# A change to a kernel

A Trainium2 kernel in raw Bass. Each change is traced through the code before it is run; then its result is given, and at the end why.

## The inputs

From the reference program:

~~~python
D_MODEL = 1024
BATCH = 1
SEQ = 1024
DEPTH = 1
DEC_BATCH = 8
DEC_SEQ = 16
PAST_LEN = 128
CHUNK = 64
WINDOW = 128
W_CHUNKS = WINDOW // CHUNK
HEAD_DIM = 64
N_HEADS = D_MODEL // HEAD_DIM
N_KV_HEADS = 4
GROUP = N_HEADS // N_KV_HEADS
Q_DIM = N_HEADS * HEAD_DIM
KV_DIM = N_KV_HEADS * HEAD_DIM
D_CONV = D_MODEL
CONV_W = 3
D_FF = ((8 * D_MODEL // 3 + 255) // 256) * 256
EPS = 1e-6
NEG_INF = -1e30
SCALE = HEAD_DIM ** -0.5
SPLITS = list(np.cumsum([D_CONV, D_CONV, D_CONV, Q_DIM, KV_DIM, KV_DIM, D_MODEL]))
IN_COLS = 3 * D_CONV + Q_DIM + 2 * KV_DIM + 2 * D_MODEL
kernel_name = "hybrid_shortconv_swa_sink_stream_step"
_drawn_inputs = setup_inputs
def setup_inputs(seed: int = 0) -> dict:
    key = jax.random.key(seed)
    ks = jax.random.split(key, 18)
    f32 = jnp.float32
    cache_len = min(WINDOW, PAST_LEN)
    nrm = lambda k, shape, s: jax.random.normal(k, shape, f32) * s
    return {
        "x_prompt": nrm(ks[0], (BATCH, SEQ, D_MODEL), 1.0),
        "x_sample": nrm(ks[1], (DEC_BATCH, DEC_SEQ, D_MODEL), 1.0),
        "state_conv": nrm(ks[2], (DEPTH, DEC_BATCH, CONV_W - 1, D_CONV), 1.0),
        "cache_k": nrm(ks[3], (DEPTH, DEC_BATCH, cache_len, N_KV_HEADS, HEAD_DIM), 1.0),
        "cache_v": nrm(ks[4], (DEPTH, DEC_BATCH, cache_len, N_KV_HEADS, HEAD_DIM), 1.0),
        "norm_mix_w": 1.0 + nrm(ks[5], (DEPTH, D_MODEL), 0.02),
        "w_in": nrm(ks[6], (DEPTH, D_MODEL, IN_COLS), D_MODEL ** -0.5),
        "conv_w": nrm(ks[7], (DEPTH, CONV_W, D_CONV), CONV_W ** -0.5),
        "q_norm_w": 1.0 + nrm(ks[8], (DEPTH, HEAD_DIM), 0.02),
        "k_norm_w": 1.0 + nrm(ks[9], (DEPTH, HEAD_DIM), 0.02),
        "sinks": nrm(ks[10], (DEPTH, N_HEADS), 0.5),
        "w_out": nrm(ks[11], (DEPTH, D_MODEL, D_MODEL), D_MODEL ** -0.5),
        "norm_ffn_w": 1.0 + nrm(ks[12], (DEPTH, D_MODEL), 0.02),
        "w_gate": nrm(ks[13], (DEPTH, D_MODEL, D_FF), D_MODEL ** -0.5),
        "w_up": nrm(ks[14], (DEPTH, D_MODEL, D_FF), D_MODEL ** -0.5),
        "w_down": nrm(ks[15], (DEPTH, D_FF, D_MODEL), D_FF ** -0.5),
    }
def setup_inputs(seed=0):
    import zlib
    import numpy as np
    out = dict(_drawn_inputs(seed))
    spreads = {}
    factors = {'q_norm_w': 8.0, 'sinks': 64.0, 'norm_ffn_w': 4.287}
    for name, (base, spread) in spreads.items():
        noise = np.random.default_rng([zlib.crc32(name.encode()), seed]).standard_normal(out[name].shape)
        drawn = base * np.exp(spread * noise) if base else spread * noise
        out[name] = __import__('jax').numpy.asarray(drawn.astype(out[name].dtype))
    for name, factor in factors.items():
        out[name] = (out[name] * factor).astype(out[name].dtype)
    return out
~~~

## The kernel

This version passes the check below. Parts that the changes do not touch are left out, as marked.

~~~python
from contextlib import ExitStack
import numpy as np
import concourse.bass as bass
from concourse import mybir
F32, F32R, BF16 = mybir.dt.float32, mybir.dt.float32r, mybir.dt.bfloat16
ALU = mybir.AluOpType
ACT = mybir.ActivationFunctionType
AX_X = mybir.AxisListType.X
P = 128
D = 1024
SEQ = 1024
DEC_B, DEC_T = 8, 16
TOK = SEQ + DEC_B * DEC_T
NT = TOK // P
NG = 3
G = TOK // NG
KT = D // P
HD = 64
NH, NKV = D // HD, 4
NV = NKV * HD
D_FF = 2816
FC = 256
NCH = D_FF // FC
EPS = 1e-6
NEG = -1e30
# ... lines 26 to 31 left out
UW = UP0 + DEC_B * (2 + DEC_T)
# ... lines 33 to 40 left out
STEPS = 8
SLOTS = 3 * STEPS
PASSES = ((0, 0), (0, 1), (1, 0))
DU = 5
# ... lines 45 to 49 left out
TILE_COL = {0: 0, 2: P, 1: 2 * P, 3: 3 * P, 4: 0, 6: P, 8: 2 * P, 5: 3 * P, 7: 4 * P}
SECOND = (((2 * P, 0, 2 * P),), ((3 * P, 0, 2 * P), (2 * P + HD, 2 * P, HD)))
MIX = ((0, 1, 0, P), (2, 3, P, P), (4, 5, 0, P), (6, 7, P, P), (8, 8, 2 * P, HD))
# ... lines 53 to 88 left out
def build(nc, io):
    ctx = ExitStack()
    with ctx:
        def sb(name, shape, dt=F32):
            return ctx.enter_context(nc.sbuf_tensor(name, shape, dt))
        def sem(name):
            return ctx.enter_context(nc.semaphore(name))
        def overlay(name, nbytes, *groups):
            out = []
            for group in groups:
                with ExitStack() as inner:
                    out.append([inner.enter_context(nc.sbuf_tensor(n, s, d)) for n, s, d in group])
            ctx.enter_context(nc.sbuf_tensor(name, [P, nbytes // 4], F32))
            return out
        (xs, xc, [_, xc_f]) = overlay(
            "xs_space", 2 * KT * TOK * 4,
            [("x_hi", [P, KT, TOK], F32R), ("x_lo", [P, KT, TOK], F32R)],
            [("xc_hi", [P, 7, 4, 320], F32R), ("xc_lo", [P, 7, 4, 320], F32R)],
            [("xc_pad", [P, 7, 4, 320], F32), ("xc_full", [P, 7, 4, 320], F32)])
        ([O], [xn_f, wbc_f, raw_f0, raw_f1, ring_o]) = overlay(
            "o_space", KT * TOK * 4,
# ... lines 110 to 136 stand in the diff
        ([raw0, raw1, w_hi0, w_lo0, w_hi1, w_lo1], [ring_w, h_act0, h_act1], [_, _, gate0, _, gate1],
         [_, junk]) = overlay(
            "w_space", 6 * SLAB * 4,
            [("w_raw0", [P, SLAB], F32), ("w_raw1", [P, SLAB], F32), ("w_hi0", [P, SLAB], F32R), ("w_lo0", [P, SLAB], F32R),
             ("w_hi1", [P, SLAB], F32R), ("w_lo1", [P, SLAB], F32R)],
            [("ring_w", [P, 1, 2, 512], F32R), ("h_act0", [P, 2, 2, 640], F32R), ("h_act1", [P, 2, 2, 640], F32R)],
# ... lines 143 to 149 left out
        u2_f = sb("u2", [P, 320])
        ident = sb("ident", [P, P])
        ones2 = sb("ones2", [P, 2])
        ones1 = sb("ones1", [P, 1])
        tails = sb("tails", [P, KT, 2 + 2 * DEC_B])
        stT = sb("stT", [P, DEC_B, 2, KT])
        cwT = sb("cwT", [P, 3, KT])
        qnw = sb("qnw", [P, 1])
        knw = sb("knw", [P, 1])
        eps = sb("eps", [P, 1])
        sinkb = sb("sinkb", [P, NH])
        sinkS = sb("sinkS", [P, 2])
        neghalf = sb("neghalf", [P, 9])
        ss = sb("ss", [P, NT])
        sd = sb("sd", [P, NT])
# ... lines 165 to 171 stand in the diff
        tout = U[0:2 + 2 * DEC_B, 0:D]
        banks = ctx.enter_context(nc.psum_tensor("banks", [P, 8, 512], F32))
        scores = banks[:, 3:5, :].rearrange("p b (h k) -> p (b h) k", k=2 * P)
        const_in = sem("const_in")
        x_in = [sem(f"x_in{t}") for t in range(NT)]
        raw_in = [sem("raw_in0"), sem("raw_in1")]
        cache_in = [sem("cache_in0"), sem("cache_in1")]
        wbc_in = sem("wbc_in")
        consts_made = sem("consts_made")
        w_hi, w_lo = sem("w_hi_ready"), sem("w_lo_ready")
        sq_done, sd_done, rms_done, xn_ready = sem("sq_done"), sem("sd_done"), sem("rms_done"), sem("xn_ready")
        xw_ready = sem("xw_ready")
# ... lines 184 to 190 left out
        pads_done, masks_done = sem("pads_done"), sem("masks_done")
        qs_staged, sq_staged, k_step = sem("qs_staged"), sem("sq_staged"), sem("k_step")
        qk_staged, v_staged = sem("qk_staged"), sem("v_staged")
        s0_done, s0_used, rs_ready = sem("s0_done"), sem("s0_used"), sem("rs_ready")
        s1_done, s2_done, s3_done = sem("scores_done"), sem("probsT_done"), sem("pv_done")
        soft_done, exp_done, p_ready = sem("soft_done"), sem("exp_done"), sem("p_ready")
        pt_ready, o_done = sem("pt_ready"), sem("o_done")
# ... lines 198 to 220 left out
        cache_k = io["cache_k"][0].rearrange("b n h d -> b n (h d)")
        cache_v = io["cache_v"][0].rearrange("b n h d -> b n (h d)")
# ... lines 223 to 256 left out
        def mix_cols(buf, i, first, count):
            _, _, off, w = MIX[i]
# ... lines 259 to 263 left out
        def _(sp):
            def load(slab, halves_of):
                if not (isinstance(slab.n, int) and slab.n < 2):
                    sp.wait_ge(w_lo, slab.n - 1)
                for dst, src in halves_of:
                    sp.dma_start(dst, src).then_inc(raw_in[slab.slot], 16)
            def cols(slab, w, c0):
                dst = raw[slab.slot][:, :].rearrange("p (k c) -> p k c", k=KT)
                load(slab, [(dst[:, h:h + 4, :], w[:, h:h + 4, bass.ds(c0, P)]) for h in (0, 4)])
            def x_tile(t):
                sp.dma_start(X[:, t, :], xp[t] if t < NT - 1 else xsm).then_inc(x_in[t], 16)
# ... lines 275 to 279 left out
            sp.dma_start(wbc_p[:, :], io["norm_mix_w"][0].partition_broadcast(P)).then_inc(wbc_in, 16)
# ... lines 281 to 287 left out
            with sp.Fori(0, 2) as i:
                for j in range(4):
                    slab = Slab(Q_SLAB + j, 4, i)
                    dst = raw[slab.slot][:, :].rearrange("p (k s c) -> p k s c", k=KT, s=2)
                    load(slab, [(dst[:, :, h, :], w_q[:, :, bass.ds(i, 1), h, j, :].rearrange("p k a d -> p k (a d)"))
                                for h in range(2)])
            def pair_loads(i):
                for jj in range(2):
                    for c, off in enumerate((H_OFF, C_OFF, B_OFF, GC_OFF)):
                        cols(Slab(PAIR_SLAB + 4 * jj + c, 10, i), w_in, off + (2 * i + jj) * P)
                for jj in range(2):
                    cols(Slab(PAIR_SLAB + 8 + jj, 10, i), w_in, GA_OFF + (2 * i + jj) * P)
            with sp.Fori(0, 2) as i:
                pair_loads(i)
            with sp.Fori(2, 4) as i:
                pair_loads(i)
            def rows(slab, w, k0, hf):
                load(slab, [(raw[slab.slot][:, k * 512:(k + 1) * 512],
# ... lines 306 to 312 stand in the diff
            for c in range(4):
                for hf in range(2):
                    rows(Slab(OUT_SLAB + 2 * c + hf), w_out, 2 * c, hf)
            sp.wait_ge(m_lo, 4)
            sp.dma_start(wbc_f[:, :], io["norm_ffn_w"][0].partition_broadcast(P)).then_inc(wbc_in, 16)
            def raw_is_free(r):
                if r >= 2:
                    sp.wait_ge(f_lo, SLOT0[r - 1])
            def load_pair(p, c, m):
# ... lines 322 to 324 left out
                for k in range(0, KT, 2):
                    dst = raw_f[r % 2][:, k * FC:(k + 2) * FC].rearrange("p (k c) -> p k c", k=2)
                    sp.dma_start(dst, w[:, k:k + 2, c * FC:(c + 1) * FC]).then_inc(f_raw[r % 2], 16)
# ... lines 328 to 335 left out
            def store_rows(p):
                row0 = ROW0[down_unit(p, NCH - 1)]
                for hf in range(2):
                    for n, t in enumerate(PASS_TILES[p]):
                        sp.wait_ge(y_free, row0 + len(PASS_TILES[p]) * hf + n + 1)
                        dst = yp[t] if t < NT - 1 else ysm
                        sp.dma_start(dst[:, hf * 512:(hf + 1) * 512], X[:, t, hf * 512:(hf + 1) * 512]).then_inc(y_out, 16)
# ... lines 343 to 352 left out
            sp.wait_ge(y_out, 16 * 2 * NT)
        @block.gpsimd
        def _(gp):
            gp.memset(ident[:, :], 0.0).then_inc(consts_made, 1)
            gp.wait_ge(consts_made, 1)
            gp.affine_select(out=ident[:, :], in_=ident[:, :], compare_op=ALU.not_equal, fill=1.0, base=0,
                             pattern=[[-1, P]], channel_multiplier=1).then_inc(consts_made, 1)
            gp.memset(eps[:, :], EPS).then_inc(consts_made, 1)
            gp.memset(blockones[:, :], 0.0).then_inc(consts_made, 1)
# ... lines 362 to 365 left out
            for s in range(2):
                half = slice(HD * s, HD * (s + 1))
                gp.memset(blockones[half, half], 1.0).then_inc(consts_made, 1)
                gp.memset(ones2[half, s:s + 1], 1.0).then_inc(consts_made, 1)
# ... lines 370 to 377 left out
            for s in range(2):
                gp.dma_start(qnw[HD * s:HD * (s + 1), :], io["q_norm_w"].rearrange("a d -> d a")).then_inc(const_in, 16)
                gp.dma_start(knw[HD * s:HD * (s + 1), :], io["k_norm_w"].rearrange("a d -> d a")).then_inc(const_in, 16)
            gp.dma_start(sinkb[:, :], io["sinks"][0].partition_broadcast(P)).then_inc(const_in, 16)
            sink_rows = io["sinks"][0].rearrange("(a r) -> r a", a=2)
            for r in range(8):
                gp.dma_start(sinkS[DEC_T * r:DEC_T * (r + 1), :], sink_rows[r].partition_broadcast(DEC_T),
                             allow_slow_non_contiguous=True).then_inc(const_in, 16)
            split_lo(Slab(2))
            gp.wait_ge(norm_lo, 2 * NT)
            gp.memset(V[:, 0, :], 0.0).then_inc(pads_done, 1)
            for a in range(2):
# ... lines 390 to 412 stand in the diff
            gp.dma_start(io["new_v_prompt"][0, 0].rearrange("n h d -> n (h d)"), V[:, NT - 1, :]).then_inc(small_out, 16)
            gp.dma_start(io["new_v_sample"][0].rearrange("b n h d -> (b n) (h d)"), V[:, NT, :]).then_inc(small_out, 16)
            with gp.Fori(0, 2) as i:
                for j in range(4):
                    split_lo(Slab(Q_SLAB + j + 1, 4, i))
            def stage(i, t):
                par, q = t % 2, STEPS * i + t
# ... lines 420 to 424 left out
                blocks = bass.ds(4 * i, 4)
                q_t = O[:, blocks, t * P:(t + 1) * P]
# ... lines 427 to 429 left out
                for s in range(2):
                    own = ones2[:, s:s + 1].broadcast_to([P, 4 * DEC_T]).rearrange("p (h c) -> p h c", h=4)
                    gp.tensor_tensor(qs[:, par, s, :, :], q_s, own, ALU.mult).then_inc(qs_staged, 1)
                gp.wait_ge(qs_staged, 2 * q + 2)
                q_bd = qs[:, par, :, :, :].rearrange("p s h c -> p (s h c)")
                gp.tensor_tensor(sqs[:, :, :, :].rearrange("p s h c -> p (s h c)"), q_bd, q_bd, ALU.mult)\
                    .then_inc(sq_staged, 1)
                for dst in (k_hi[:, par, :], k_full[:, :]):
                    ins = gp.tensor_tensor(dst, kT[:, bass.ds(i, 1), t * P:(t + 2) * P].rearrange("p a k -> p (a k)"),
                                           qnw[:, :].broadcast_to([P, 2 * P]), ALU.mult)
                ins.then_inc(k_step, 1)
                if t >= 1:
                    gp.wait_ge(s1_done, 3 * (q - 1) + 2)
                gp.wait_ge(k_step, q + 1)
                gp.tensor_tensor(k_lo[:, :], k_full[:, :], k_hi[:, par, :].bitcast(F32), ALU.subtract)
                gp.tensor_tensor(q_lo[:, :, :], q_t, q_hi[:, par, :, :].bitcast(F32), ALU.subtract).then_inc(qk_staged, 1)
                gp.wait_ge(s0_used, q + 1)
                gp.tensor_tensor(rs[:, par, :], ms[:, par, :], neghalf[:, :], ALU.pow).then_inc(rs_ready, 1)
# ... lines 448 to 454 stand in the diff
            gp.wait_ge(pads_done, 3)
            gp.wait_ge(const_in, 16 * 15)
            gp.wait_ge(consts_made, 11)
            with gp.Fori(0, 2) as i:
                stage(i, 0)
                for t in range(STEPS):
                    split_lo(Slab(PAIR_SLAB + t + 1, 10, i))
                    if t + 1 < STEPS:
                        stage(i, t + 1)
                for jj in range(2):
                    split_lo(Slab(PAIR_SLAB + 9 + jj, 10, i))
# ... lines 466 to 498 left out
        def _(act):
            def split_hi(slab, *free):
# ... lines 501 to 503 left out
                act.activation(ws[slab.slot][0][:, :], raw[slab.slot][:, :], ACT.Copy).then_inc(w_hi, 1)
            def norm_squares(ph, t):
# ... lines 506 to 511 left out
                act.activation(scratch, X[:, t, :], ACT.Square, accum_out=ss[:, t:t + 1]).then_inc(sq_done, 1)
            def norm_roots(ph, t0, t1):
                act.wait_ge(sq_done, (NT + 6) * ph + t1 + 1)
                act.activation(sd[:, t0:t1], ss[:, t0:t1], ACT.Sqrt, bias=eps[:, :], scale=1.0 / D).then_inc(sd_done, t1 - t0)
# ... lines 516 to 518 left out
            def norm_hi_part(t):
                for h in range(2):
                    idx = 2 * t + h
                    act.wait_ge(nT_done, idx + 1)
                    src = banks[:, norm_bank(t, h), :].rearrange("p (k c) -> p k c", k=4)
                    act.activation(xs[0][:, 4 * h:4 * h + 4, t * P:(t + 1) * P], src, ACT.Copy).then_inc(norm_hi, 1)
# ... lines 525 to 529 left out
            def v_rows(t):
                act.wait_ge(v_ready, t + 1)
                act.activation(V[:, 1 + t, :], banks[:, t % DU, 0:NV], ACT.Copy).then_inc(v_done, 1)
# ... lines 533 to 545 left out
            def k_root(w):
# ... lines 547 to 549 left out
                act.activation(kr[:, w % 3, :], banks[:, 3 + w % 2, 0:G], ACT.Sqrt, bias=eps[:, :],
                               scale=1.0 / HD).then_inc(k_sd, 1)
            for w in range(6):
                g = w % 3
                act.wait_ge(gemm_ready, w + 1)
                if w >= 2:
                    act.wait_ge(k_ms, w - 1)
                act.activation(S[:, w % 2, :], banks[:, g, 0:G], ACT.Square).then_inc(sq_done, 1)
                k_root(w)
# ... lines 559 to 566 stand in the diff
                for j in range(4):
                    split_hi(Slab(Q_SLAB + j + 1, 4, i), "f", Q_FEAT + 4 * i + j - 1)
                    for g in range(NG):
                        act.wait_ge(gemm_ready, 3 * (Q_FEAT + 4 * i + j) + g + 1)
                        act.activation(O[:, bass.ds(4 * i + j, 1), g * G:(g + 1) * G].rearrange("p a c -> p (a c)"),
                                       banks[:, g, 0:G], ACT.Copy).then_inc(bank_free[g], 1)
            act.wait_ge(kout_done, 1)
            act.dma_start(io["new_k_prompt"][0, 0].rearrange("n h d -> n (h d)"), kout[:, 0, :]).then_inc(kstore_out, 16)
            act.dma_start(io["new_k_sample"][0].rearrange("b n h d -> (b n) (h d)"), kout[:, 1, :])\
                .then_inc(kstore_out, 16)
            def out_attention(i, t, u):
                z = SLOTS * i + 3 * t + u
                act.wait_ge(s3_done, z + 1)
                if u < 2:
# ... lines 581 to 603 stand in the diff
                bank = banks[:, g, 0:G]
                jj, kind = (c // 4, c % 4) if c < 8 else (c - 8, 4)
                if kind == 0:
                    act.wait_ge(gemm_ready, 3 * f + g + 1)
                    act.wait_ge(kstore_out, 32)
                    act.wait_ge(merged, 6 * i + 1)
                    act.activation(A[:, jj, g * G:(g + 1) * G], bank, ACT.Copy).then_inc(bank_free[g], 1)
                elif kind >= 3:
                    e = 12 * i + (3 * jj if kind == 3 else 6 + 3 * jj) + g
                    act.wait_ge(gemm_ready, 3 * f + g + 1)
                    slot = (3 * jj + g) % 2
                    if c > 3 or g > 1:
                        act.wait_ge(sg_used, e - 1)
                    act.activation(S[:, slot, :], bank, ACT.Tanh, scale=0.5).then_inc(bank_free[g], 1)
# ... lines 618 to 635 left out
            def merged_hi(c):
# ... lines 637 to 641 left out
                act.activation(acts[c % 2][:, :, 0, :], O[:, 2 * c:2 * c + 2, :], ACT.Copy).then_inc(m_hi, 1)
# ... lines 643 to 655 left out
            def slot_hi(n):
# ... lines 657 to 673 left out
                act.activation(slot_view(n, 0), slot_source(n), ACT.Copy).then_inc(f_hi, 1)
            def mix_hi(i):
                t0, t1, _, _ = MIX[i]
                act.wait_ge(tr_done, 2 * (t1 + 1))
                for x, name in ((B11, "B11"), (B21, "B21"), (B22, "B22")):
                    act.activation(mix_cols(xc_f, i, x, 1), mix_block(i, name), ACT.Copy).then_inc(xc_copy, 1)
                act.wait_ge(xc_copy, 3 * i + 3)
                act.activation(mix_cols(xc[0], i, 0, 3), mix_cols(xc_f, i, 0, 3), ACT.Copy).then_inc(xc_hi, 1)
# ... lines 682 to 702 left out
            def pair(p, c, m):
# ... lines 704 to 720 left out
                else:
                    act.wait_ge(c11_done, q + 1)
                    act.wait_ge(h_mul, 3 * (ci + 1))
                    act.activation(h_act[ci % 2][:, 0, :, 0:2 * nb], g[:, :, 0:2 * nb], ACT.Copy).then_inc(h_hi, 1)
# ... lines 725 to 746 left out
        def _(dve):
            def norm_scale(ph, t):
# ... lines 749 to 751 left out
                dve.reciprocal(rms[:, t:t + 1], sd[:, t:t + 1]).then_inc(rms_done, 1)
# ... lines 753 to 757 left out
                dve.scalar_tensor_tensor(out=xn[:, t % 2, :], in0=X[:, t, :], scalar=rms[:, t:t + 1], in1=wbc[:, :],
                                         op0=ALU.mult, op1=ALU.mult).then_inc(xn_ready, 1)
            def norm_lo_part(t):
                for h in range(2):
                    idx = 2 * t + h
                    dve.wait_ge(norm_hi, idx + 1)
                    src = banks[:, norm_bank(t, h), :].rearrange("p (k c) -> p k c", k=4)
                    where = (slice(None), slice(4 * h, 4 * h + 4), slice(t * P, (t + 1) * P))
                    dve.tensor_tensor(xs[1][where], src, xs[0][where].bitcast(F32), ALU.subtract).then_inc(norm_lo, 1)
# ... lines 767 to 774 left out
            for w in range(6):
                a, g = divmod(w, 3)
                dve.wait_ge(k_sd, w + 1)
                dve.reciprocal(kr[:, w % 3, :], kr[:, w % 3, :]).then_inc(k_rs, 1)
                dve.wait_ge(k_rs, w + 1)
                dve.scalar_tensor_tensor(out=kT[:, a, P + g * G:P + (g + 1) * G], in0=banks[:, g, 0:G], scalar=knw[:, :],
                                         in1=kr[:, w % 3, :], op0=ALU.mult, op1=ALU.mult).then_inc(bank_free[g], 1)
# ... lines 782 to 787 left out
            def after_s0(i, t):
                q, par = STEPS * i + t, t % 2
                dve.wait_ge(s0_done, q + 1)
                dve.tensor_scalar(ms[:, par, :], banks[:, 7, 0:9], HD * EPS, None, ALU.add)
                dve.tensor_scalar(ks[:, par, :], banks[:, 7, P:2 * P], qnw[:, :], None, ALU.mult).then_inc(s0_used, 1)
            def out_transposed(i, t, u):
                z = SLOTS * i + 3 * t + u
                dve.wait_ge(s2_done, z + 1)
                n = 4 * P if u < 2 else P
                dst = PT[:, :, :, :].rearrange("p k h q -> p k (h q)")[:, :, 0:n]
                dve.tensor_copy(dst, banks[:, 5:7, 0:n]).then_inc(pt_ready, 1)
            def softmax_bias(i, t, u):
                z, par = SLOTS * i + 3 * t + u, t % 2
                n = 4 if u < 2 else 1
# ... lines 802 to 829 stand in the diff
            def sample_view(buf, off):
                return buf[:, UP0:UW].rearrange("p (b c) -> p b c", b=DEC_B)[:, :, off:off + DEC_T]
            def sample_cols(a):
                return a[:, SEQ:TOK].rearrange("p (b c) -> p b c", b=DEC_B)
            def conv(i, jj, g):
                lo, hi = u_parts(g)
                base = 18 * i + 3 * (3 * jj + g)
                dve.wait_ge(bank_free[g], PAIR_FEAT + 10 * i + 4 * jj + 2)
                for k in range(3):
                    w = cwT[:, k, bass.ds(2 * i + jj, 1)]
                    if k:
                        dve.wait_ge(conv_step, base + k)
                    parts = [(A[:, jj, lo:hi], U[:, lo + k:hi + k])]
                    if g == 2:
                        parts.append((sample_cols(A[:, jj, :]), sample_view(U, k)))
                    for y, src in parts:
                        if k == 0:
                            ins = dve.tensor_scalar(y, src, w, None, ALU.mult)
                        else:
                            ins = dve.scalar_tensor_tensor(out=y, in0=src, scalar=w, in1=y, op0=ALU.mult, op1=ALU.add)
                    ins.then_inc(conv_step, 1)
                if g == 2:
                    j = bass.ds(2 * i + jj, 1)
                    dve.tensor_copy(tails[:, j, 0:2].rearrange("p a r -> p (a r)"), U[:, UP0 - 2:UP0])
                    dve.tensor_copy(tails[:, j, 2:].rearrange("p a (b r) -> p (a b) r", r=2),
                                    sample_view(U, 2)[:, :, DEC_T - 2:DEC_T]).then_inc(tail_step, 1)
            def unit(i, c, g):
                f = PAIR_FEAT + 10 * i + c
                bank = banks[:, g, 0:G]
                jj, kind = (c // 4, c % 4) if c < 8 else (c - 8, 4)
                a = A[:, jj, g * G:(g + 1) * G]
                if kind == 1:
# ... lines 862 to 867 left out
                    ins = dve.tensor_tensor(U[:, 2 + lo:2 + hi], bank[:, 0:hi - lo], A[:, jj, lo:hi], ALU.mult)
                    if g == 2:
                        ins = dve.tensor_tensor(sample_view(U, 2),
                                                bank[:, hi - lo:G].rearrange("p (b c) -> p b c", b=DEC_B),
                                                sample_cols(A[:, jj, :]), ALU.mult)
                    ins.then_inc(bank_free[g], 1)
                elif kind == 2:
                    dve.wait_ge(gemm_ready, 3 * f + g + 1)
                    dve.wait_ge(conv_step, 18 * i + 9 * (jj + 1))
                    dve.tensor_tensor(a, bank, a, ALU.mult).then_inc(bank_free[g], 1)
                elif kind == 3:
                    dve.wait_ge(bank_free[g], f + 1)
                    dve.scalar_tensor_tensor(out=a, in0=S[:, (3 * jj + g) % 2, :], scalar=1.0, in1=a, op0=ALU.add,
                                             op1=ALU.mult).then_inc(sg_used, 1)
                elif kind == 4:
# ... lines 883 to 885 left out
                    dve.wait_ge(o_done, SLOTS * min2(i))
                    dve.scalar_tensor_tensor(out=o, in0=S[:, (3 * jj + g) % 2, :], scalar=1.0, in1=o, op0=ALU.add,
                                             op1=ALU.mult).then_inc(sg_used, 1)
                    dve.wait_ge(sg_used, e + 1)
                    dve.tensor_tensor(o, o, a, ALU.add).then_inc(merged, 1)
# ... lines 891 to 894 left out
            dve.memset(U[:, 0:2], 0.0).then_inc(merged, 1)
# ... lines 896 to 991 left out
            def pair(p, c, m):
# ... lines 993 to 1002 left out
                if m == 0:
# ... lines 1004 to 1007 left out
                    for at, src, w in SECOND[p]:
                        ins = dve.tensor_tensor(g[:, 0, at:at + w], banks[:, 3, src:src + w], u2[:, src:src + w], ALU.add)
# ... lines 1010 to 1016 left out
                for at, src, w in SECOND[p]:
                    ins = dve.tensor_tensor(g[:, 1, at:at + w], u3[:, src:src + w], g[:, 1, at:at + w], ALU.mult)
# ... lines 1019 to 1025 left out
                for at, src, w in SECOND[p]:
                    ins = dve.tensor_tensor(g[:, 0, at:at + w], tmp[:, src:src + w], g[:, 0, at:at + w], ALU.mult)
# ... lines 1028 to 1091 left out
        def _(pe):
            def feature_unit(slot, free, g, hooks={}, bank=None):
# ... lines 1094 to 1096 left out
                for kt in range(KT):
                    if kt in hooks:
                        hooks[kt]()
                    for n, (w, x) in enumerate(PASSES):
                        mm = pe.matmul(banks[:, bank, 0:G], ws[slot][w][:, kt * P:(kt + 1) * P],
                                       xs[x][:, kt, g * G:(g + 1) * G],
                                       start=(kt == 0 and n == 0), stop=(kt == KT - 1 and n == 2))
                mm.then_inc(gemm_ready, 1)
            def norm_transpose(t):
                pe.wait_ge(xn_ready, t + 1)
                for h in range(2):
# ... lines 1108 to 1110 left out
                    for k in range(4):
                        kt = 4 * h + k
                        mm = pe.transpose(banks[:, norm_bank(t, h), k * P:(k + 1) * P],
                                          xn_p[:, t % 2, kt * P:(kt + 1) * P], ident[:, :])
                    mm.then_inc(nT_done, 1)
            pe.wait_ge(consts_made, 11)
            def v_unit(t, half):
                for k in range(KT // 2):
                    for n, (w, x) in enumerate(PASSES):
                        mm = pe.matmul(banks[:, t % DU, 0:NV], xs[x][:, 4 * half + k, t * P:(t + 1) * P],
# ... lines 1121 to 1133 left out
            for t in range(NT):
# ... lines 1135 to 1139 left out
                mm = v_unit(t, 0)
# ... lines 1141 to 1144 left out
                elif t == NT - 1:
                    mm.then_inc(v_half_used, 1)
# ... lines 1147 to 1165 left out
            pe.transpose(banks[:, 5, P:P + 24], rows_cw, ident[0:24, 0:24]).then_inc(smallT, 1)
            for t in range(2):
                for a in range(2):
                    mm = pe.transpose(banks[:, 6, (2 * t + a) * P:(2 * t + a + 1) * P],
                                      kT[:, a, (NT - 1 + t) * P:(NT + t) * P], ident[:, :])
            mm.then_inc(kt_ready, 1)
# ... lines 1172 to 1178 stand in the diff
                    pe.matmul(banks[:, 7, 2 * h:2 * h + 2], sqst[:, h, :], ones2[:, :], start=True, stop=True)
                pe.matmul(banks[:, 7, 8:9], sqs[:, :, :, :].rearrange("p s h c -> p (s h c)"), ones1[:, :],
                          start=True, stop=True)
                pe.transpose(banks[:, 7, P:2 * P], ck[:, par, :], ident[:, :]).then_inc(s0_done, 1)
            def s1(i, t, u):
                z, par = SLOTS * i + 3 * t + u, t % 2
                if 3 * t + u:
                    pe.wait_ge(exp_done, z)
# ... lines 1187 to 1199 stand in the diff
                        for n, (q_part, k_part) in enumerate(((q_hi[:, par, b, :], k_hi[:, par, :]),
                                                              (q_hi[:, par, b, :], k_lo[:, :]),
                                                              (q_lo[:, b, :], k_hi[:, par, :]))):
                            for s in range(2):
                                half = slice(HD * s, HD * (s + 1))
                                mm = pe.matmul(scores[:, 2 * s + jj, :], q_part[half], k_part[half],
                                               start=False, stop=(jj == 1 and n == 2), skip_group_check=True)
                else:
# ... lines 1208 to 1214 stand in the diff
                                       qs[:, par, :, :, :].rearrange("p s h c -> p (s h c)"), keys,
                                       start=False, stop=(k == 1), skip_group_check=True)
                mm.then_inc(s1_done, 1)
            def s2(i, t, u):
                z = SLOTS * i + 3 * t + u
                pe.wait_ge(p_ready, z + 1)
                for k in range(2):
                    for h in range(4 if u < 2 else 1):
                        mm = pe.transpose(banks[:, 5 + k, h * P:(h + 1) * P], Pb[:, (3 * t + u) % 2, h, k * P:(k + 1) * P],
                                          ident[:, :])
                mm.then_inc(s2_done, 1)
            def s3(i, t, u, s0_before=None):
                z, par = SLOTS * i + 3 * t + u, t % 2
                pe.wait_ge(v_staged, STEPS * i + t + 1)
                pe.wait_ge(pt_ready, z + 1)
                if 3 * t + u:
                    pe.wait_ge(o_done, z)
                if s0_before is not None:
                    pe.wait_ge(s0_used, STEPS * i + s0_before + 1)
                if u < 2:
                    for s in range(2):
                        for k in range(2):
                            for e in range(2):
                                mm = pe.matmul(banks[HD * e:HD * (e + 1), 7, s * P:(s + 1) * P],
# ... lines 1239 to 1253 stand in the diff
                    f = PAIR_FEAT + 10 * i + t
                    for u in range(3):
                        before = None if 3 * t + u == 0 else ((t, u - 1) if u else (t - 1, 2))
                        s1(i, t, u)
                        def middle():
                            if before is not None:
                                s2(i, *before)
                            if u == 2 and t + 1 < STEPS:
# ... lines 1262 to 1281 left out
            for h in range(2):
                pe.wait_ge(bank_free[h], OUT_FEAT)
                for k in range(4):
                    mm = pe.transpose(banks[0:2 + 2 * DEC_B, h, k * P:(k + 1) * P], tails[:, 4 * h + k, :], ident[:, :])
                mm.then_inc(tailsT, 1)
            def row_unit(bank, slot, act_slot, t):
                for k in range(2):
                    for n, (w, x) in enumerate(PASSES):
                        mm = pe.matmul(banks[:, bank, :], acts[act_slot][:, k, x, t * P:(t + 1) * P],
                                       ws[slot][w][:, k * 512:(k + 1) * 512],
                                       start=(k == 0 and n == 0), stop=(k == 1 and n == 2))
                mm.then_inc(d_ready, 1)
# ... lines 1294 to 1306 left out
            def mix_transposes(i):
# ... lines 1308 to 1315 left out
                for t in sorted({t0, t1}):
                    pe.wait_ge(xn_ready, NT + t + 1)
                    for h in range(2):
                        for k in range(4):
                            kt = 4 * h + k
                            mm = pe.transpose(banks[:, 2 * (t - t0) + h, k * P:(k + 1) * P],
                                              xn_f[:, t % 2, kt * P:(kt + 1) * P], ident[:, :])
                        mm.then_inc(tr_done, 1)
# ... lines 1324 to 1332 left out
            def product(p, q, n, j, start):
                pe.wait_ge(f_lo, n + 1)
                nb, bank = HALF[p], BANK_OF_PROD[j]
                for k in range(4):
                    for z, (w, x) in enumerate(PASSES):
                        mm = pe.matmul(banks[:, bank, 0:nb], ring(n)[:, w, k * P:(k + 1) * P],
# ... lines 1339 to 1364 left out
            def down(p, c, between={}):
# ... lines 1366 to 1368 left out
                for hf in range(2):
                    pe.wait_ge(f_lo, SLOT0[r] + 2 * hf + 2)
                    for z, t in enumerate(tiles):
# ... lines 1372 to 1374 left out
                        for k in range(2):
                            for o, (w, x) in enumerate(PASSES):
                                rows = h_act[ci % 2][:, x, k, TILE_COL[t]:TILE_COL[t] + P]
                                mm = pe.matmul(banks[:, 4 + n % 4, :], rows, ring(SLOT0[r] + 2 * hf + k)[:, w, :],
# ... lines 1379 to 1398 left out
def kernel(**inputs):
# ... lines 1400 to 1403 left out
    for name in _INS:
        a = np.ascontiguousarray(inputs[name])
        arrays[f"in_{name}"] = a
        io[name] = nc.dram_tensor(f"in_{name}", a.shape, mybir.dt.from_np(a.dtype), kind="ExternalInput").ap()
    for name, shape in _OUTS:
        io[name] = nc.dram_tensor(f"out_{name}", shape, F32, kind="ExternalOutput").ap()
# ... lines 1410 to 1412 left out
~~~

## The check

Each version is built for the chip and then run in the instruction-level simulator with its race detector on. The run must end, and the outputs must be finite and agree with the reference within bounds. A version can fail by a data race, a semaphore race, a deadlock, NaN or inf, wrong values, a read of memory that it has not written, or a refusal by the build. The simulator fills memory that was never written with NaN and refuses most reads of bytes that still belong to an earlier tile.

## Change 1, to the kernel above

~~~diff
--- before.py
+++ after.py
@@ -110,27 +110,27 @@
             [("O", [P, KT, TOK], F32)],
             [("xn_f", [P, 2, D], F32), ("wbc_f", [P, D], F32), ("raw_f0", [P, 2048], F32), ("raw_f1", [P, 2048], F32),
              ("ring_o", [P, 2, 2, 512], F32R)])
-        ([X], [V, kT, q_hi, k_hi, vst, ck, cv, ks, ksmp, vsmp, qs, mask, window, halves, ones_row]) = overlay(
+        ([X], [V, kT, q_hi, k_hi, vst, ck, cv, ks, vsmp, qs, mask, window]) = overlay(
             "x_space", NT * D * 4,
             [("X", [P, NT, D], F32)],
             [("V", [P, NT + 1, NKV * HD], F32), ("kT", [P, 2, P + TOK], F32),
              ("q_hi", [P, 2, 4, P], F32R), ("k_hi", [P, 2, 2 * P], F32R), ("v_stage", [P, 2, 2, P], F32),
-             ("cache_k_rows", [P, 2, P], F32), ("cache_v_rows", [P, 2, P], F32), ("cache_kT", [P, 2, P], F32),
-             ("sample_kT", [P, P], F32), ("sample_v", [P, P], F32), ("q_sample", [P, 2, 2, 4, DEC_T], F32),
-             ("mask", [2, 3, 2 * P], BF16), ("window", [1, 2 * P - DEC_T], BF16),
-             ("halves", [2, P], BF16), ("ones_row", [1, P], BF16)])
+             ("cache_k_rows", [P, 2, P], F32), ("cache_v_twice", [P, 2, 2, 2, HD], F32),
+             ("cache_kT", [P, 2, P], F32), ("sample_v_twice", [P, 2, 2, HD], F32), ("q_sample", [P, 2, 2, 4, DEC_T], F32),
+             ("mask", [P, 3, 2 * P], BF16), ("window", [P, 2 * P - DEC_T], BF16)])
         act_bytes = 2 * 2 * TOK * 4
-        ([xn_p, scratch_p, wbc_p, blockones], [Pb, PT, sqst, sqs, q_lo, k_lo], [act0], [S_f, ring_s, p1_f]) = overlay(
+        ([xn_p, scratch_p, wbc_p, blockones], [Pb, PT, sqst, sqs, q_lo, k_lo, ksmp], [act0], [S_f, ring_s, p1_f]) = overlay(
             "act0_space", act_bytes,
             [("xn_p", [P, 2, D], F32), ("scratch_p", [P, D], F32), ("wbc_p", [P, D], F32), ("blockones", [P, P], F32)],
             [("probs", [P, 2, 4, 2 * P], F32), ("probsT", [P, 2, 4, P], F32), ("q_sq", [P, 4, P], F32),
              ("q_sample_sq", [P, 2, 4, DEC_T], F32),
-             ("q_lo", [P, 4, P], F32R), ("k_lo", [P, 2 * P], F32R)],
+             ("q_lo", [P, 4, P], F32R), ("k_lo", [P, 2 * P], F32R), ("sample_kT", [P, P], F32)],
             [("act0", [P, 2, 2, TOK], F32R)],
             [("w_sums", [P, 2, 3, 512], F32), ("ring_s", [P, 1, 2, 512], F32R), ("prod1", [P, 320], F32)])
-        ([A, U, S, k_full], [act1], [ring_a, u3_f]) = overlay(
+        ([A, U, S, k_full, halves], [act1], [ring_a, u3_f]) = overlay(
             "act1_space", act_bytes,
-            [("branch", [P, 2, TOK], F32), ("u", [P, UW], F32), ("gate", [P, 2, G], F32), ("k_full", [P, 2 * P], F32)],
+            [("branch", [P, 2, TOK], F32), ("u", [P, UW], F32), ("gate", [P, 2, G], F32), ("k_full", [P, 2 * P], F32),
+             ("halves", [P, P], BF16)],
             [("act1", [P, 2, 2, TOK], F32R)],
             [("ring_a", [P, 4, 2, 512], F32R), ("u3", [P, 320], F32)])
         acts = [act0, act1]
@@ -165,7 +165,7 @@
         rms = sb("rms", [P, NT])
         ms = sb("ms", [P, 2, 9])
         rs = sb("rs", [P, 2, 9])
-        soft = sb("soft", [P, 9, 4])
+        soft = sb("soft", [P, 7, 4])
         kr = A[:, 0, :].rearrange("p (r g) -> p r g", r=NG)
         kout = A[:, 1, 0:4 * P].rearrange("p (t c) -> p t c", t=2)
         rows_st, rows_cw = A[:, 1, 4 * P:5 * P], A[0:24, 1, 5 * P:6 * P]
@@ -306,7 +306,7 @@
                              w[:, bass.ds(k0 + k, 1), hf * 512:(hf + 1) * 512].rearrange("p a c -> p (a c)"))
                             for k in range(2)])
             sp.wait_ge(o_done, 2 * SLOTS)
-            sp.wait_ge(cache_in[0], 32 * (STEPS + 1))
+            sp.wait_ge(cache_in[0], 48 * (STEPS + 1))
             sp.wait_ge(small_out, 32)
             for t in range(NT):
                 x_tile(t)
@@ -390,23 +390,28 @@
                 gp.memset(kT[:, a, 0:P], 0.0).then_inc(pads_done, 1)
             gp.memset(mask[:, :, :], 0.0).then_inc(masks_done, 1)
             gp.memset(halves[:, :], 1.0).then_inc(masks_done, 1)
-            gp.memset(ones_row[:, :], 1.0).then_inc(masks_done, 1)
-            gp.memset(window[:, :], NEG).then_inc(masks_done, 1)
-            gp.wait_ge(masks_done, 4)
-            for v in (1, 2):
-                gp.affine_select(out=mask[:, v, :], in_=mask[:, v, :], compare_op=ALU.is_ge, fill=NEG, base=0,
-                                 pattern=[[1, 2 * P]], channel_multiplier=-HD).then_inc(masks_done, 1)
-            gp.affine_select(out=mask[:, 0, :], in_=mask[:, 0, :], compare_op=ALU.is_ge, fill=NEG, base=-P,
-                             pattern=[[1, 2 * P]], channel_multiplier=0).then_inc(masks_done, 1)
-            gp.affine_select(out=halves[:, :], in_=halves[:, :], compare_op=ALU.is_ge, fill=0.0, base=0,
-                             pattern=[[1, P]], channel_multiplier=-HD).then_inc(masks_done, 1)
-            gp.memset(window[:, P - DEC_T:P], 0.0).then_inc(masks_done, 1)
-            gp.wait_ge(masks_done, 9)
-            for v in range(3):
-                gp.affine_select(out=mask[:, v, :], in_=mask[:, v, :], compare_op=ALU.is_ge, fill=NEG, base=3 * HD - 1,
-                                 pattern=[[-1, 2 * P]], channel_multiplier=HD).then_inc(masks_done, 1)
-            gp.affine_select(out=halves[:, :], in_=halves[:, :], compare_op=ALU.is_ge, fill=0.0, base=HD - 1,
-                             pattern=[[-1, P]], channel_multiplier=HD).then_inc(masks_done, 1)
+            gp.memset(window[:, :], 0.0).then_inc(masks_done, 1)
+            gp.wait_ge(masks_done, 3)
+            gp.memset(window[0:2, 0:P - DEC_T], NEG).then_inc(masks_done, 1)
+            gp.memset(window[0:2, P:2 * P - DEC_T], NEG).then_inc(masks_done, 1)
+            for s in range(2):
+                own = slice(HD * s, HD * (s + 1))
+                for v in (1, 2):
+                    gp.affine_select(out=mask[own, v, :], in_=mask[own, v, :], compare_op=ALU.is_ge, fill=NEG, base=0,
+                                     pattern=[[1, 2 * P]], channel_multiplier=-HD).then_inc(masks_done, 1)
+                gp.affine_select(out=mask[own, 0, :], in_=mask[own, 0, :], compare_op=ALU.is_ge, fill=NEG, base=-P,
+                                 pattern=[[1, 2 * P]], channel_multiplier=0).then_inc(masks_done, 1)
+                gp.affine_select(out=halves[own, :], in_=halves[own, :], compare_op=ALU.is_ge, fill=0.0, base=0,
+                                 pattern=[[1, P]], channel_multiplier=-HD).then_inc(masks_done, 1)
+            gp.wait_ge(masks_done, 13)
+            for s in range(2):
+                own = slice(HD * s, HD * (s + 1))
+                for v in range(3):
+                    gp.affine_select(out=mask[own, v, :], in_=mask[own, v, :], compare_op=ALU.is_ge, fill=NEG, base=3 * HD - 1,
+                                     pattern=[[-1, 2 * P]], channel_multiplier=HD).then_inc(masks_done, 1)
+                gp.affine_select(out=halves[own, :], in_=halves[own, :], compare_op=ALU.is_ge, fill=0.0, base=HD - 1,
+                                 pattern=[[-1, P]], channel_multiplier=HD).then_inc(masks_done, 1)
+            gp.wait_ge(masks_done, 21)
             split_lo(Slab(3))
             split_lo(Slab(4))
             gp.wait_ge(v_done, NT)
@@ -448,7 +453,8 @@
                 if t == 0:
                     gp.tensor_tensor(ksmp[:, :], kT[:, bass.ds(i, 1), SEQ + P:SEQ + 2 * P].rearrange("p a k -> p (a k)"),
                                      qnw[:, :].broadcast_to([P, P]), ALU.mult)
-                    gp.tensor_copy(vsmp[:, :], V[:, NT, bass.ds(i * P, P)])
+                    gp.tensor_copy(vsmp[:, :, :, :], V[:, NT, bass.ds(i * P, P)].rearrange("p (s a d) -> p s a d", s=2, a=1)
+                                   .broadcast_to([P, 2, 2, HD]))
                 gp.tensor_copy(vst[:, par, :, :], V[:, t:t + 2, bass.ds(i * P, P)]).then_inc(v_staged, 1)
             for g in range(NG):
                 gp.wait_ge(bank_free[g], Q_FEAT + 4)
@@ -559,8 +565,10 @@
                 if w == 2:
                     split_hi(Slab(4), "f", 0)
             def cache_loads(i, t):
-                for cache, dst in ((cache_k, ck), (cache_v, cv)):
-                    act.dma_start(dst[:, t % 2, :], cache[t][:, bass.ds(i * P, P)]).then_inc(cache_in[t % 2], 16)
+                act.dma_start(ck[:, t % 2, :], cache_k[t][:, bass.ds(i * P, P)]).then_inc(cache_in[t % 2], 16)
+                for a in range(2):
+                    act.dma_start(cv[:, t % 2, :, a, :], cache_v[t][:, bass.ds(i * P, P)]
+                                  .rearrange("p (s d) -> p s d", s=2)).then_inc(cache_in[t % 2], 16)
             act.wait_ge(norm_lo, 2 * NT)
             cache_loads(0, 0)
             with act.Fori(0, 2) as i:
@@ -581,23 +589,29 @@
                     dst = O[:, bass.ds(4 * i, 4), t * P:(t + 1) * P].rearrange("p (s b) q -> p s b q", s=2)[:, :, u, :]
                     src = banks[:, 7, 0:2 * P].rearrange("p (b q) -> p b q", b=2)
                 else:
-                    dst = O[:, bass.ds(4 * i, 4), SEQ + t * DEC_T:SEQ + (t + 1) * DEC_T]
-                    src = banks[:, 7, 0:4 * DEC_T].rearrange("p (b q) -> p b q", b=4)
+                    for e in range(2):
+                        half = slice(HD * e, HD * (e + 1))
+                        dst = O[half, bass.ds(4 * i, 4), SEQ + t * DEC_T:SEQ + (t + 1) * DEC_T]
+                        src = banks[half, 7, 0:P].rearrange("p (b e q) -> p b e q", e=2, q=DEC_T)[:, :, e, :]
+                        ins = act.activation(dst, src, ACT.Copy, scale=0.5)
+                    ins.then_inc(o_done, 1)
+                    return
                 act.activation(dst, src, ACT.Copy, scale=0.5).then_inc(o_done, 1)
             def exps(i, t, u):
                 z, par = SLOTS * i + 3 * t + u, t % 2
                 p = Pb[:, (3 * t + u) % 2]
                 n = 4 if u < 2 else 1
-                act.wait_ge(soft_done, 7 * z + 5)
+                act.wait_ge(soft_done, 6 * z + 3)
                 for h in range(n):
                     c = 4 * u + 2 * (h % 2) + h // 2 if u < 2 else 8
                     scale = rs[:, par, c:c + 1]
-                    act.activation(p[:, h, :], scores[:, h, :], ACT.Exp, bias=soft[:, 3, h:h + 1], scale=scale,
-                                   accum_out=soft[:, 5, h:h + 1])
-                act.activation(soft[:, 6, 0:n], soft[:, 4, 0:n], ACT.Exp).then_inc(exp_done, 1)
-                act.wait_ge(soft_done, 7 * z + 7)
+                    act.activation(p[:, h, :], scores[:, h, :], ACT.Exp, bias=soft[:, 2, h:h + 1], scale=scale,
+                                   accum_out=soft[:, 4, h:h + 1])
+                act.wait_ge(soft_done, 6 * z + 4)
+                act.activation(soft[:, 5, 0:n], soft[:, 3, 0:n], ACT.Exp).then_inc(exp_done, 1)
+                act.wait_ge(soft_done, 6 * z + 6)
                 for h in range(n):
-                    ins = act.activation(p[:, h, :], p[:, h, :], ACT.Copy, scale=soft[:, 8, h:h + 1])
+                    ins = act.activation(p[:, h, :], p[:, h, :], ACT.Copy, scale=soft[:, 6, h:h + 1])
                 ins.then_inc(p_ready, 1)
             def unit(i, c, g):
                 f = PAIR_FEAT + 10 * i + c
@@ -802,28 +816,27 @@
                 if u < 2:
                     r = rs[:, par, 4 * u:4 * u + 4].rearrange("p (j s) -> p s j", s=2)
                     sink = sinkb[:, bass.ds(8 * i, 8)].rearrange("p (s j) -> p s j", s=2)[:, :, 2 * u:2 * u + 2]
-                    st = [soft[:, k, 0:4].rearrange("p (s j) -> p s j", s=2) for k in range(9)]
+                    st = [soft[:, k, 0:4].rearrange("p (s j) -> p s j", s=2) for k in range(4)]
                 else:
                     r, sink = rs[:, par, 8:9], sinkS[:, bass.ds(i, 1)]
-                    st = [soft[:, k, 0:1] for k in range(9)]
+                    st = [soft[:, k, 0:1] for k in range(4)]
                 dve.wait_ge(s1_done, z + 1)
-                dve.tensor_reduce(soft[:, 0, 0:n], scores[:, 0:n, :], AX_X, ALU.max).then_inc(soft_done, 1)
+                dve.tensor_reduce(soft[:, 0, 0:n], scores[:, 0:n, :], AX_X, ALU.max, negate=True).then_inc(soft_done, 1)
                 dve.wait_ge(rs_ready, STEPS * i + t + 1)
-                dve.wait_ge(soft_done, 7 * z + 1)
+                dve.wait_ge(soft_done, 6 * z + 1)
                 dve.tensor_tensor(st[1], st[0], r, ALU.mult).then_inc(soft_done, 1)
-                dve.wait_ge(soft_done, 7 * z + 2)
-                dve.tensor_tensor(st[2], st[1], sink, ALU.max).then_inc(soft_done, 1)
-                dve.wait_ge(soft_done, 7 * z + 3)
-                dve.tensor_scalar(soft[:, 3, 0:n], soft[:, 2, 0:n], -1.0, None, ALU.mult).then_inc(soft_done, 1)
-                dve.wait_ge(soft_done, 7 * z + 4)
-                dve.tensor_tensor(st[4], st[3], sink, ALU.add).then_inc(soft_done, 1)
+                dve.wait_ge(soft_done, 6 * z + 2)
+                dve.scalar_tensor_tensor(out=st[2], in0=sink, scalar=-1.0, in1=st[1], op0=ALU.mult, op1=ALU.min)\
+                    .then_inc(soft_done, 1)
+                dve.wait_ge(soft_done, 6 * z + 3)
+                dve.tensor_tensor(st[3], st[2], sink, ALU.add).then_inc(soft_done, 1)
             def denominator(i, t, u):
                 z = SLOTS * i + 3 * t + u
                 n = 4 if u < 2 else 1
                 dve.wait_ge(exp_done, z + 1)
-                dve.tensor_tensor(soft[:, 7, 0:n], soft[:, 5, 0:n], soft[:, 6, 0:n], ALU.add).then_inc(soft_done, 1)
-                dve.wait_ge(soft_done, 7 * z + 6)
-                dve.reciprocal(soft[:, 8, 0:n], soft[:, 7, 0:n]).then_inc(soft_done, 1)
+                dve.tensor_tensor(soft[:, 6, 0:n], soft[:, 4, 0:n], soft[:, 5, 0:n], ALU.add).then_inc(soft_done, 1)
+                dve.wait_ge(soft_done, 6 * z + 5)
+                dve.reciprocal(soft[:, 6, 0:n], soft[:, 6, 0:n]).then_inc(soft_done, 1)
             def u_parts(g):
                 lo, hi = g * G, min((g + 1) * G, SEQ)
                 return lo, hi
@@ -1172,7 +1185,7 @@
             def s0(i, t):
                 q, par = STEPS * i + t, t % 2
                 pe.wait_ge(sq_staged, q + 1)
-                pe.wait_ge(cache_in[par], 32 * (4 * i + t // 2 + 1))
+                pe.wait_ge(cache_in[par], 48 * (4 * i + t // 2 + 1))
                 if t:
                     pe.wait_ge(o_done, SLOTS * i + 3 * (t - 1) + 1)
                 for h in range(4):
@@ -1187,13 +1200,14 @@
                 if u < 2:
                     pe.wait_ge(qk_staged, STEPS * i + t + 1)
                     for s in range(2):
+                        own = slice(HD * s, HD * (s + 1))
                         if t:
                             edges = [a.rearrange("p h (c k) -> p h c k", k=HD)[:, :, 0:4:3, :]
-                                     for a in (scores[:, 2 * s:2 * s + 2, :], mask[:, 1:3, :])]
-                            pe.matmul(edges[0], halves[:, :], edges[1], start=True, stop=False, skip_group_check=True)
+                                     for a in (scores[:, 2 * s:2 * s + 2, :], mask[own, 1:3, :])]
+                            pe.matmul(edges[0], halves[own, :], edges[1], start=True, stop=False, skip_group_check=True)
                         else:
                             for jj in range(2):
-                                pe.matmul(scores[:, 2 * s + jj, :], halves[:, :], mask[:, 0, :], start=(jj == 0),
+                                pe.matmul(scores[:, 2 * s + jj, :], halves[own, :], mask[own, 0, :], start=(jj == 0),
                                           stop=False, skip_group_check=True)
                     for jj in range(2):
                         b = 2 * u + jj
@@ -1208,7 +1222,7 @@
                     pe.wait_ge(s0_used, STEPS * i + t + 1)
                     pe.wait_ge(v_staged, STEPS * i + t + 1)
                     off = P - DEC_T - DEC_T * t
-                    pe.matmul(scores[:, 0, P:2 * P], ones_row[:, :], window[:, off:off + P], start=True, stop=False,
+                    pe.matmul(scores[:, 0, P:2 * P], halves[:, :], window[:, off:off + P], start=True, stop=False,
                               skip_group_check=True)
                     for k, keys in enumerate((ks[:, par, :], ksmp[:, :])):
                         mm = pe.matmul(scores[:, 0, k * P:(k + 1) * P],
@@ -1239,15 +1253,13 @@
                                                vst[:, par, k, HD * s:HD * (s + 1)], PT[:, k, 2 * s + e, :],
                                                start=(k == 0), stop=(k == 1))
                 else:
-                    for e in range(2):
-                        half = slice(HD * e, HD * (e + 1))
-                        for s in range(2):
-                            out = banks[half, 7, 2 * DEC_T * s:2 * DEC_T * (s + 1)]
-                            for k, v in enumerate((cv[:, par, :], vsmp[:, :])):
-                                rows = PT[:, k, 0, :].rearrange("p (s h c) -> p s h c", s=2, h=4)[:, s, e:e + 3:2, :]
-                                mm = pe.matmul(out, v[:, HD * s:HD * (s + 1)], rows, start=(k == 0), stop=(k == 1))
+                    for s in range(2):
+                        for k, v in enumerate((cv[:, par, s, :, :], vsmp[:, s, :, :])):
+                            twice = v.rearrange("p a d -> p (a d)")
+                            mm = pe.matmul(banks[:, 7, HD * s:HD * (s + 1)], twice, PT[:, k, 0, HD * s:HD * (s + 1)],
+                                           start=(k == 0), stop=(k == 1))
                 mm.then_inc(s3_done, 1)
-            pe.wait_ge(masks_done, 13)
+            pe.wait_ge(masks_done, 21)
             with pe.Fori(0, 2) as i:
                 s0(i, 0)
                 for t in range(STEPS):
~~~

### Trace

**Step 1. Hunks.**
- x_space: `ksmp`, `halves`, `ones_row` leave; `cv` and `vsmp` double; `mask` and `window` get 128 partitions.
- act0_space gains `sample_kT`; act1_space gains `halves`.
- `soft` goes from 9 to 7 rows.
- The SP wait on `cache_in[0]` becomes 48*(STEPS+1).
- GpSimd mask building: `masks_done` reaches 21.
- `vsmp` is copied twice through a broadcast.
- `cache_loads`: three DMAs per step.
- `out_attention` u == 2: two half reads of bank 7. `exps`: new waits and rows.
- DVE softmax: six increments per z, with `negate=True` and a fused min.
- PE: s0 wait 48, masks from `own` rows in banks 3 and 4, sample mask through `halves`, sample PV into bank 7, final wait 21.

**Step 2. Does x_space still fit?** Limit 9*1024*4 = 36864 bytes. V 10240, kT 10240, q_hi 4096, k_hi 2048, v_stage 2048 give 28672. ck 1024 gives 29696, cv 2048 gives 31744, ks 1024 gives 32768, vsmp 1024 gives 33792, qs 1024 gives 34816, mask 1536 gives 36352, window 480 gives 36832. That leaves 32 bytes.

**Step 3. act0_space and act1_space.** Both limits are 18432. act0: 8192 + 4096 + 2048 + 512 + 2048 + 1024 + 512 = 18432, an exact fit. act1: A 9216, S 3072, k_full 1024 and halves 256 make 13568. `UP0` is defined in a left-out line; `U[:, UP0 - 2:UP0]` as the prompt tail and data starting at column 2 give 1026, so UW = 1170 and U is 4680. The sum is 18248, below the limit.

**Step 4. Can another overlay member touch the moved tiles?** `sample_kT` sits at bytes 17920 to 18432. The norm-phase group of act0 ends at 8192 + 4096 + 4096 + 512 = 16896, so nothing early overlaps it. Later `act0` covers it, as it covers `probs`, whose last use follows the last read of `ksmp` in s1(1,7,2). `halves` is beside A and S; `act1` replaces them after merging, and the merge waits on `o_done`, which follows s3(1,7,2), later than s1(1,7,2) on PE. The exact waits of `merged_hi` are in left-out lines.

**Step 5. masks_done by count.** Three memsets give 3, and the wait is 3. Two window memsets give 5; each s adds 2 + 1 + 1 = 4, so 13, and the wait is 13. Each s then adds 3 + 1, so 21. GpSimd and PE both wait for 21. Every in-place second select follows a wait on the first. Nothing in this chain waits on another engine, so the added GpSimd wait cannot block.

**Step 6. Mask contents.** For `halves[own]`, local row p keeps 1 where c >= 64p and c <= 64p + 63: row 0 has columns 0-63, row 1 has 64-127, rows 2 to 63 are all zero. For v = 1, 2, row 0 keeps keys 0-191 and row 1 keys 64-255. For v = 0 the keys start at 128. Rows from 2 hold 0 or the finite -1e30, and multiplying by 0 gives no NaN. So the K = 64 product equals the old K = 2 product. This needs the channel index to start at the operand's first partition for s = 1. The Trainium skill does not say how `affine_select` counts; an absolute count would leave rows 64 up without a mask. This remains a residual risk.

**Step 7. The sample mask.** `window` is zero everywhere except rows 0 and 1, where columns 0-111 and 128-239 are NEG. At t = 0, off = 112 and keys 0-15 are open; at t = 3, off = 64 opens 48-63; at t = 7, off = 0 opens 112-127. `halves` rows 64 and 65 are nonzero but meet window zeros. Rows 0 and 1 each cover one half of the outputs, so NEG is added exactly once. All 128 rows of both are written by full memsets, so no unwritten bytes are read.

**Step 8. Row tiles and PSUM.** Does the K = 64 mask at partition 64 collide? The Trainium skill's PSUM page warns against two row tiles writing one bank × quadrant. `scores[:, 2s:2s+2, :]` is bank 3+s, and the q·k matmuls with `q_part[half]` also put row half s into bank 3+s. Thus mask and scores of one bank use the same row tile. `start=True` clears the bank, and the unmasked middle keys are overwritten first, then accumulated. At t = 0 only jj = 0 has start, with jj = 1 in disjoint columns.

**Step 9. Cache loads.** `cv[:, par, :, a, :]` is [P,2,64], and the source rearranges to [P,2,64]. Both a copies are loaded, 3*16 = 48 per step. s0 waits 48*(4i + t//2 + 1): 48 at (0,0), 144 at (0,4), 384 at (1,6). SP waits 432, nine loads; the old 32*9 also meant nine. The slot-reuse guard is in left-out lines, and s3 was already the last reader of `cv`.

**Step 10. vsmp.** The source [P,2,1,64] is broadcast to [P,2,2,64], both in SBUF with three free dims. It precedes the `vst` copy that raises `v_staged`; s3 waits on `v_staged`. The shape agrees with `vsmp[:, s, :, :]`, rearranged to [P,128].

**Step 11. Sample PV.** The stationary is 128 columns (a d), the moving operand `PT[:, k, 0, 64s:64s+64]`, the output bank 7 columns 64s to 64s+63. Partition 64a+d holds v column d for every head. Head h of group s sits at column 64s + 16h + c. ACT reads `(b e q)`: column 32b + 16e + q with b = 2s + h//2 and e = h%2, the same destination block and half as before. Source and destination are both [64,4,16]. The s = 1 start clears bits, not data, and s = 0 is already finished. Columns reach 127, and s0 writes bank 7 at 0-8 and 128-255; `s0_before` with `s0_used`, and `o_done`, guard the bank. The first half read carries no increment, but ScalarE is a strict FIFO and `o_done` rides on the second completion.

**Step 12. Softmax values.** Row 0 is -max, row 1 is -max*r, row 2 is min(-sink, row 1) = -max(max*r, sink), row 3 is row 2 + sink. These equal the old rows 3 and 4, given that `negate` acts on the result. The fused operands share the [P,2,2] or [P,1] shape and start at partition 0.

**Step 13. Softmax order.** Per z: increments 1 to 4 in `softmax_bias`, 5 and 6 in `denominator`. At z = 0 ACT waits 3, 4, 6; at z = 1, 9, 10, 12; at z = 47, 285, 286, 288. Does ACT write row 4 or 5 for z+1 while DVE still reads z? ACT has waited for 6z+6 by then. Does DVE overwrite rows 2 or 3 early? `denominator(z)` has waited for `exp_done` z+1, and that increment follows both reads. Row 6 for z+1 is written after `exp_done` z+2, which ACT raises after the copies of z. The in-place reciprocal has its wait on 6z+5. The early start at 6z+3 still follows the reduce of banks 3 and 4, so ACT and DVE do not read them together. Row indices stay below 7.

**Step 14. Weighing.** No printed line gives a count or layout fault. The riskiest new access is the K = 64 mask matmul at partition 64, closed by `halves[own, :]` and `mask[own, ...]` being fully memset and selected before `pe.wait_ge(masks_done, 21)`, with bank 3+s matching row half s. Residual risks are the channel origin of `affine_select` and left-out waits. The forecast is a pass; were it to fail, wrong values would be likeliest.

Verdict before the run: it passes the check (chance of passing: 85 in 100).

### Result

The version passed the check. It also gave the right result on a Trainium2 chip.

## Why change 1 passed

A near version failed with a data race:

~~~text
PsumBankConflict: PSUM bank conflict (core 0): PE WRITE(banks) and the earlier Activation WRITE(banks) both use PSUM bank 7, partitions 0-31, and nothing orders them: the earlier instruction is Activation instruction #119 and engine PE is only synchronized with Activation instructions through #110.
Prior Instruction I-2701 : ACT Activation wait:S[soft_done]>=R[Activation_tmp_2698] out=[dt.float32@banks_set+3856:[[4096, 128], [1, 4]]] in=[dt.float32@banks_set+3852:[[4096, 128], [1, 4]], 0, 1, 0] func=ActivationFunctionType.Exp  update:S[exp_done]++1
[cut]
~~~

From that version to this one:

~~~diff
--- before.py
+++ after.py
@@ -166,5 +166,5 @@
         ms = sb("ms", [P, 2, 9])
         rs = sb("rs", [P, 2, 9])
-        soft = sb("soft", [P, 3, 4])
+        soft = sb("soft", [P, 7, 4])
         kr = A[:, 0, :].rearrange("p (r g) -> p r g", r=NG)
         kout = A[:, 1, 0:4 * P].rearrange("p (t c) -> p t c", t=2)
@@ -173,5 +173,4 @@
         banks = ctx.enter_context(nc.psum_tensor("banks", [P, 8, 512], F32))
         scores = banks[:, 3:5, :].rearrange("p b (h k) -> p (b h) k", k=2 * P)
-        stats = banks[:, 7, 2 * P:2 * P + 6 * 4].rearrange("p (k h) -> p k h", h=4)
         const_in = sem("const_in")
         x_in = [sem(f"x_in{t}") for t in range(NT)]
@@ -603,15 +602,15 @@
                 p = Pb[:, (3 * t + u) % 2]
                 n = 4 if u < 2 else 1
-                act.wait_ge(soft_done, 7 * z + 3)
+                act.wait_ge(soft_done, 6 * z + 3)
                 for h in range(n):
                     c = 4 * u + 2 * (h % 2) + h // 2 if u < 2 else 8
                     scale = rs[:, par, c:c + 1]
                     act.activation(p[:, h, :], scores[:, h, :], ACT.Exp, bias=soft[:, 2, h:h + 1], scale=scale,
-                                   accum_out=soft[:, 0, h:h + 1])
-                act.wait_ge(soft_done, 7 * z + 5)
-                act.activation(stats[:, 4, 0:n], stats[:, 3, 0:n], ACT.Exp).then_inc(exp_done, 1)
-                act.wait_ge(soft_done, 7 * z + 7)
+                                   accum_out=soft[:, 4, h:h + 1])
+                act.wait_ge(soft_done, 6 * z + 4)
+                act.activation(soft[:, 5, 0:n], soft[:, 3, 0:n], ACT.Exp).then_inc(exp_done, 1)
+                act.wait_ge(soft_done, 6 * z + 6)
                 for h in range(n):
-                    ins = act.activation(p[:, h, :], p[:, h, :], ACT.Copy, scale=soft[:, 1, h:h + 1])
+                    ins = act.activation(p[:, h, :], p[:, h, :], ACT.Copy, scale=soft[:, 6, h:h + 1])
                 ins.then_inc(p_ready, 1)
             def unit(i, c, g):
@@ -818,27 +817,25 @@
                     r = rs[:, par, 4 * u:4 * u + 4].rearrange("p (j s) -> p s j", s=2)
                     sink = sinkb[:, bass.ds(8 * i, 8)].rearrange("p (s j) -> p s j", s=2)[:, :, 2 * u:2 * u + 2]
-                    st = [stats[:, k, 0:4].rearrange("p (j s) -> p s j", s=2) for k in range(4)]
-                    bias = soft[:, 2, 0:4].rearrange("p (j s) -> p s j", s=2)
+                    st = [soft[:, k, 0:4].rearrange("p (s j) -> p s j", s=2) for k in range(4)]
                 else:
                     r, sink = rs[:, par, 8:9], sinkS[:, bass.ds(i, 1)]
-                    st, bias = [stats[:, k, 0:1] for k in range(4)], soft[:, 2, 0:1]
+                    st = [soft[:, k, 0:1] for k in range(4)]
                 dve.wait_ge(s1_done, z + 1)
-                dve.tensor_reduce(stats[:, 0, 0:n], scores[:, 0:n, :], AX_X, ALU.max, negate=True).then_inc(soft_done, 1)
+                dve.tensor_reduce(soft[:, 0, 0:n], scores[:, 0:n, :], AX_X, ALU.max, negate=True).then_inc(soft_done, 1)
                 dve.wait_ge(rs_ready, STEPS * i + t + 1)
-                dve.wait_ge(soft_done, 7 * z + 1)
+                dve.wait_ge(soft_done, 6 * z + 1)
                 dve.tensor_tensor(st[1], st[0], r, ALU.mult).then_inc(soft_done, 1)
-                dve.wait_ge(soft_done, 7 * z + 2)
-                dve.scalar_tensor_tensor(out=bias, in0=sink, scalar=-1.0, in1=st[1], op0=ALU.mult, op1=ALU.min)\
+                dve.wait_ge(soft_done, 6 * z + 2)
+                dve.scalar_tensor_tensor(out=st[2], in0=sink, scalar=-1.0, in1=st[1], op0=ALU.mult, op1=ALU.min)\
                     .then_inc(soft_done, 1)
-                dve.tensor_tensor(st[2], st[1], sink, ALU.add).then_inc(soft_done, 1)
-                dve.wait_ge(soft_done, 7 * z + 4)
-                dve.tensor_scalar(st[3], st[2], 0.0, None, ALU.min).then_inc(soft_done, 1)
+                dve.wait_ge(soft_done, 6 * z + 3)
+                dve.tensor_tensor(st[3], st[2], sink, ALU.add).then_inc(soft_done, 1)
             def denominator(i, t, u):
                 z = SLOTS * i + 3 * t + u
                 n = 4 if u < 2 else 1
                 dve.wait_ge(exp_done, z + 1)
-                dve.tensor_tensor(stats[:, 5, 0:n], stats[:, 4, 0:n], soft[:, 0, 0:n], ALU.add).then_inc(soft_done, 1)
-                dve.wait_ge(soft_done, 7 * z + 6)
-                dve.reciprocal(soft[:, 1, 0:n], stats[:, 5, 0:n]).then_inc(soft_done, 1)
+                dve.tensor_tensor(soft[:, 6, 0:n], soft[:, 4, 0:n], soft[:, 5, 0:n], ALU.add).then_inc(soft_done, 1)
+                dve.wait_ge(soft_done, 6 * z + 5)
+                dve.reciprocal(soft[:, 6, 0:n], soft[:, 6, 0:n]).then_inc(soft_done, 1)
             def u_parts(g):
                 lo, hi = g * G, min((g + 1) * G, SEQ)
~~~

The place most easily broken is the ordering of the softmax statistics while PE works one item behind. `s1(i, t, u)` is issued before `s2(i, *before)`, so ACT and DVE can be in the softmax of z while PE still handles z-1. This version keeps every statistic in SBUF through `soft = sb("soft", [P, 7, 4])`, and the waits 6z+3, 6z+4 and 6z+6 order ACT with DVE.

The near version put six rows of them in bank 7: `stats = banks[:, 7, 2 * P:2 * P + 6 * 4]`. The message's ACT output, 3856, is 7*512 + 256 + 16, row 4 of `stats`; its input, 3852, is row 3. So I-2701 is `act.activation(stats[:, 4, 0:n], ...)`.

PE's bank 7 writers in the attention code are `s0` and `s3`. Between them they wait for `o_done`, `pt_ready`, `s0_used`, `cache_in` and staging; by the message, what PE has waited for does not cover that Exp. The message names no PE instruction; the likely one is an `s3` or `s0` issued after the item's `s1`.

The columns need not overlap. The rule, from the message and the Trainium skill's PSUM page, is that two engines on one bank and quadrant must be ordered. With `soft` in SBUF, ACT's remaining bank 7 accesses in the printed attention code are the output reads, which `o_done` reports to PE.

The trace in hindsight. Steps 11 and 13 decided it: step 11 lists what uses bank 7 and names `o_done` and `s0_used` as its guards, and step 13 orders the `soft` rows. Neither says that keeping the statistics out of bank 7 is what avoids the near version's conflict.



The pass settles, for the simulator and for the chip run, step 6's doubt: `affine_select` on `own` rows gave the right masks for s = 1. It also bears out `negate=True` in step 12. Steps 3, 4 and 9 rested partly on left-out lines (`UP0`, the waits of `merged_hi`, the slot-reuse guard). Step 13's early-overwrite question also closes by printed lines for all but the first item of each `i`: `s1` of z+1 waits for `exp_done` z+1. That wait stands under `if 3 * t + u:`, so from z = 23 to z = 24 the order rests on left-out lines.

To carry over. When softmax temporaries are moved or renumbered in a pipeline where PE runs an item behind, check which PSUM bank each one occupies and whether every other engine's accesses to that bank, reads included, are ordered against it; disjoint columns do not help.
